# A change to a kernel

A Trainium2 kernel in Tile. Each change is traced through the code before it is run; then its result is given, and at the end why.

## The inputs

From the reference program:

~~~python
D_MODEL = 2048
BATCH = 1
SEQ = 512
DEPTH = 2
CHUNK = 64
N_META = 16
D_A = D_MODEL // 2
CONV_WIDTH = 31
H_B = 8
DH_B = D_MODEL // (2 * H_B)
D_C = D_MODEL // 8
H_IDX = 16
D_IDX = 64
TOPK_MAX = 256
Q_BLOCK = 128
N_BUCKETS = 32
MAX_DISTANCE = 128
D_MIX_EVEN = D_A + H_B * DH_B
EVEN_SPLITS = (D_A, D_A, D_A, H_B * DH_B, D_C, H_B * DH_B, H_IDX * D_IDX, D_IDX, H_IDX)
P_EVEN = sum(EVEN_SPLITS)
H_C = 16
DK_C = D_MODEL // H_C
DV_C = D_MODEL // H_C
D_REC = H_C * DK_C
N_EVEN = (DEPTH + 1) // 2
N_ODD = DEPTH // 2
RMS_EPS = 1e-6
LN_EPS = 1e-5
NEG_INF = -1e30
kernel_name = 'chunk_causal_hybrid_conv_dsa_hgrn2'
_drawn_inputs = setup_inputs
def setup_inputs(seed: int = 0) -> dict:
    key = jax.random.key(seed)
    ks = jax.random.split(key, 20)
    nrm = lambda k, shape, s: jax.random.normal(k, shape, jnp.float32) * s
    return {
        'x': nrm(ks[0], (BATCH, SEQ, D_MODEL), 1.0),
        'meta_tokens': nrm(ks[1], (N_META, D_MODEL), 1.0),
        'norm_gain': 1.0 + nrm(ks[2], (DEPTH, D_MODEL), 0.02),
        'final_norm_gain': 1.0 + nrm(ks[3], (D_MODEL,), 0.02),
        'rel_bias_table': nrm(ks[4], (N_BUCKETS, H_B), 0.5),
        'w_in_even': nrm(ks[5], (N_EVEN, D_MODEL, P_EVEN), D_MODEL ** -0.5),
        'conv_w': nrm(ks[6], (N_EVEN, CONV_WIDTH, D_A), CONV_WIDTH ** -0.5),
        'conv_b': nrm(ks[7], (N_EVEN, D_A), 0.01),
        'conv_ln_gain': 1.0 + nrm(ks[8], (N_EVEN, D_A), 0.02),
        'conv_ln_bias': nrm(ks[9], (N_EVEN, D_A), 0.01),
        'kv_norm_gain': 1.0 + nrm(ks[10], (N_EVEN, D_C), 0.02),
        'w_uk': nrm(ks[11], (N_EVEN, H_B, D_C, DH_B), D_C ** -0.5),
        'w_uv': nrm(ks[12], (N_EVEN, H_B, D_C, DH_B), D_C ** -0.5),
        'w_out_even': nrm(ks[13], (N_EVEN, D_MIX_EVEN, D_MODEL), D_MIX_EVEN ** -0.5),
        'w_in_odd': nrm(ks[14], (N_ODD, D_MODEL, 4 * D_REC), D_MODEL ** -0.5),
        'lb_logits': nrm(ks[15], (DEPTH, D_REC), 0.1),
        'rec_norm_gain': 1.0 + nrm(ks[16], (N_ODD, D_REC), 0.02),
        'w_out_odd': nrm(ks[17], (N_ODD, D_REC, D_MODEL), D_REC ** -0.5),
    }
def setup_inputs(seed=0):
    import zlib
    import numpy as np
    out = dict(_drawn_inputs(seed))
    spreads = {}
    factors = {'norm_gain': 2.893,
     'final_norm_gain': 8.64,
     'conv_b': 8.0,
     'conv_ln_gain': 31.73,
     'conv_ln_bias': 58.231,
     'kv_norm_gain': 8.0,
     'lb_logits': 8.0,
     'rec_norm_gain': 25.773}
    for name, (base, spread) in spreads.items():
        noise = np.random.default_rng([zlib.crc32(name.encode()), seed]).standard_normal(out[name].shape)
        drawn = base * np.exp(spread * noise) if base else spread * noise
        out[name] = __import__('jax').numpy.asarray(drawn.astype(out[name].dtype))
    for name, factor in factors.items():
        out[name] = (out[name] * factor).astype(out[name].dtype)
    return out
~~~

## The kernel

This version passes the check below. Parts that the changes do not touch are left out, as marked.

~~~python
import math
from contextlib import ExitStack
import numpy as np
import concourse.bass as bass
import concourse.tile as tile
from concourse import mybir
from concourse._compat import with_exitstack
F32 = mybir.dt.float32
F32R = mybir.dt.float32r
F16 = mybir.dt.float16
U8 = mybir.dt.uint8
AF = mybir.ActivationFunctionType
OP = mybir.AluOpType
AX = mybir.AxisListType.X
SEQ = 512
NM = 16
T = SEQ + NM
HT = T // 2
D = 2048
KT = D // 128
# ... lines 21 to 48 left out
V_RG = V_LL1 + 16
NV = V_RG + 16
S_KW, S_QI, S_C, S_GLU, S_GQ, S_GA = 0, 3, 1, 11, 27, 43
S_OE = 51
S_FQV = 67
S_G = S_FQV + 48
S_OO = S_G + 16
# ... lines 56 to 58 left out
def trunk_kernel(ctx: ExitStack, tc: tile.TileContext, x: bass.AP, w: bass.AP, wukv: bass.AP,
# ... lines 60 to 62 left out
    V, S, G, P, Q = nc.vector, nc.scalar, nc.gpsimd, nc.tensor, nc.sync
    def band(level):
        return tc.high_priority(level * 1000000)
    WGT, EVAC, SIDE, CONV = 5, 4, 3, 2
    consts = ctx.enter_context(tc.tile_pool(name="consts", bufs=1, side="left"))
    wpool = ctx.enter_context(tc.tile_pool(name="wpool", bufs=3, side="left"))
    main_ps = ctx.enter_context(tc.tile_pool(name="main_ps", bufs=3, space=bass.MemoryType.PSUM))
    side_ps = ctx.enter_context(tc.tile_pool(name="side_ps", bufs=3, space=bass.MemoryType.PSUM))
    dram = ctx.enter_context(tc.tile_pool(name="dram", bufs=1, space=bass.MemoryType.DRAM))
# ... lines 72 to 102 left out
    V.memset(c15, 1.5)
    eps_c = cst([128, 1], F32, "eps_c")
    V.memset(eps_c, EPS * 256 / D)
    eps_l = cst([128, 1], F32, "eps_l")
    V.memset(eps_l, LN_EPS)
    warm = main_ps.tile([128, 512], F32, name="mps", bufs=3)
    for _ in range(10):
        P.matmul(warm[:, :128], ones_d, ones_d, start=True, stop=True)
    bandc.__exit__(None, None, None)
    def col(c):
        return vec[:, c:c + 1]
    with band(CONV):
# ... lines 115 to 123 stand in the diff
        used, uh, ul = [t.rearrange("p (k m) -> p k m", m=128)[:, :, :m] for t in (w32, hi, lo)]
        halved[:] = [S.activation(uh, used, AF.Copy),
                     V.tensor_tensor(ul, used, uh.bitcast(F32), op=OP.subtract)]
        return hi, lo
    def stripe(s, X, wide=True, order=(0, 1), got=None, ring=None, m=128):
        cols = (slice(0, HT), slice(HT, T)) if wide else (slice(NM, T),)
        ring = [r or mps for r in ring or (None, None)]
        parts = [(r(), sl) for r, sl in zip(ring, cols)]
        parts = [(p[:, :sl.stop - sl.start], sl) for p, sl in parts]
        for n, half in enumerate(order):
            stripe_half(s, X, parts, n, half, got, m)
        return parts
    def mps():
        return main_ps.tile([128, 512], F32, name="mps", bufs=3)
    def stripe_half(s, X, parts, n, half, got=None, m=128):
        with band(WGT):
            hi, lo = got[s, half] if got and (s, half) in got else load_half(w[s, half])
        for o, sl in parts:
            products(o[:m], hi, lo, [[x[:, sl] for x in X[half * 8 + k]] for k in range(8)], n == 0, n == 1, m)
    def products(o, hi, lo, X, start, stop, m=128):
        issued = []
        for k, (xh, xl) in enumerate(X):
            ws = slice(k * 128, k * 128 + m)
            P.matmul(o, hi[:, ws], xh, start=start and k == 0, stop=False)
            P.matmul(o, hi[:, ws], xl, start=False, stop=False)
            issued.append(P.matmul(o, lo[:, ws], xh, start=False, stop=stop and k == len(X) - 1))
        return issued
    def evac(dst, parts, rstd):
        o = T - dst.shape[-1]
        for p, sl in parts:
            V.tensor_tensor(dst[:, sl.start - o:sl.stop - o], p[:dst.shape[0]], rstd[:dst.shape[0], sl],
                            op=OP.mult)
    def split2(hi, lo, src, scale=1.0):
        if scale == 1.0:
            S.activation(hi, src, AF.Copy)
            V.tensor_tensor(lo, src, hi.bitcast(F32), op=OP.subtract)
        else:
            S.activation(hi, src, AF.Copy, scale=scale)
            V.scalar_tensor_tensor(lo, src, scale, hi.bitcast(F32), op0=OP.mult, op1=OP.subtract)
    def split(pool, src, scale, gname="xh", lname="xl", n=T, bufs=KT):
        xh = pool.tile([128, T], F32R, name=gname, bufs=bufs)
        xl = pool.tile([128, T], F32R, name=lname, bufs=bufs)
        S.activation(xh[:, T - n:], src, AF.Identity, scale=scale)
        V.scalar_tensor_tensor(xl[:, T - n:], src, scale, xh[:, T - n:].bitcast(F32),
                               op0=OP.mult, op1=OP.subtract)
        return xh, xl
    def mean_bcast(ones, src, tmp, n=T, ring=(None, None)):
        pieces = []
        step = HT if n == T else n
        for o in range(0, n, step):
            p = (ring[len(pieces)] or ps1)()
            for j, s in enumerate(src):
                P.matmul(p[:, :step], ones, s[:, o:o + step], start=j == 0, stop=j == len(src) - 1)
            pieces.append((p[:, :step], slice(o, o + step)))
        return pieces
    def rstd_from(pieces, dst, eps, tmp=None, scale=1.0, eps_s=None):
        for p, sl in pieces:
            S.activation(dst[:, sl], p, AF.Ln, bias=eps, scale=scale)
            S.activation(dst[:, sl], dst[:, sl], AF.Exp, scale=-0.5)
            if tmp is not None:
                t = tmp[:, sl]
                S.activation(t, dst[:, sl], AF.Square)
                V.scalar_tensor_tensor(t, p, eps_s, t, op0=OP.add, op1=OP.mult)
                S.activation(t, t, AF.Identity, scale=-0.5 * scale, bias=c15)
                V.tensor_tensor(dst[:, sl], dst[:, sl], t, op=OP.mult)
    FORM = {1: "B11", 2: "B21", 3: "B22", 4: "T4", 5: "N1", 6: "N2", 7: "T3"}
    wsum = {}
    def sum_step(what, m, pair):
        a = {11: w[pair[0], 0], 12: w[pair[0], 1], 21: w[pair[1], 0], 22: w[pair[1], 1]}
        if what == "copy":
            dst = wsum[pair, m] = dram.tile([128, 1024], F32, name=f"ws{pair[0]}_{m}")
            src = {7: a[11], 5: a[21], 6: wsum.get((pair, 5)), 3: wsum.get((pair, 6))}[m]
            return (Q if m in (5, 7) and pair in EPAIRS else G).dma_start(dst, src)
        src = {7: a[21], 5: a[22], 6: a[11], 3: a[12]}[m]
        return G.dma_start(wsum[pair, m], src, accum_op=OP.add, max_dma_last_dim=4096)
    def product_weights(pair, m):
        return {1: w[pair[0], 0], 2: w[pair[0], 1], 4: w[pair[1], 1]}[m] if m in (1, 2, 4) else wsum[pair, m]
    EPAIRS = [(S_OE + i, S_OE + 8 + i) for i in range(8)]
    OPAIRS = [(S_OO + 2 * i, S_OO + 2 * i + 1) for i in range(8)]
    plain_steps = [("copy", m, pr) for pr in EPAIRS for m in (7, 5)]
    steps = [(what, m, pr) for g in (0, 4)
             for what, m in (("add", 7), ("add", 5), ("copy", 6), ("add", 6), ("copy", 3), ("add", 3))
# ... lines 206 to 222 stand in the diff
    def some_steps(todo, n, behind):
        with tc.issue_after(behind.ins):
            for _ in range(min(n, len(todo))):
                sum_step(*todo.pop(0))
    def paced_steps(todo, n, src, pool):
        if not todo:
            return
        with band(SIDE):
            p = pool.tile([128, 1], F32, name="pace", bufs=1)
# ... lines 232 to 242 stand in the diff
    def et(shape, dt, name, bufs):
        return epools[EROLE.get(name, "es")].tile(shape, dt, name=name, bufs=bufs)
    for role in ("em", "ec", "es", "ek", "ei"):
        eopen[role] = tc.tile_pool(name=role, bufs=2, side="right")
        epools[role] = eopen[role].__enter__()
    E = epools["ek"]
    spares = [0]
    def spare():
        spares[0] += 1
        return epools["ei"].tile([128, T], F32R, name=("kih", "kil")[spares[0] % 2], bufs=1).bitcast(F32)
    X0 = []
    first = {}
    xin = []
    last = {}
    def in_turn(queue, make):
        with ExitStack() as turn:
            if queue in last:
                turn.enter_context(tc.issue_after(last[queue].ins))
            last[queue] = make()
    def split_tile(k):
        place = ("z", 8) if k < 8 else STAGE[k - 8]
        hin = et([128, T], F32, *place) if place else spare()
        Q.dma_start(hin, x[k])
        xh = r1p.tile([128, T], F32R, name="xh", bufs=KT)
        xl = r1p.tile([128, T], F32R, name="xl", bufs=KT)
        g = col(V_G0 + k)
        in_turn("a", lambda: S.activation(xh, hin, AF.Identity, scale=g))
        in_turn("v", lambda: V.scalar_tensor_tensor(xl, hin, g, xh.bitcast(F32), op0=OP.mult, op1=OP.subtract))
        X0.append((xh, xl))
        xin.append(hin)
    def split_weights(s, half, part=None):
        m = KWM if s == S_KW else 128
        if part in (None, 0):
            w32 = wpool.tile([128, 1024], F32, name="w32", bufs=4)
            if s == S_KW:
                hi, lo = [et([128, 5, 128], F32, *(("Vt", 3), ("pt", 2))[half]).rearrange("p a b -> p (a b)")
                          .bitcast(F32R) for _ in range(2)]
            else:
                hi, lo = [wpool.tile([128, 1040], F32R, name=n, bufs=3)[:, :1024] for n in ("wh", "wl")]
            first[s, half] = hi, lo
            raw[s, half] = w32
        hi, lo = first[s, half]
        w32 = raw[s, half]
# ... lines 286 to 309 left out
    for k in range(KT):
        xh, xl = X0[k]
# ... lines 312 to 320 left out
    with band(EVAC):
        for k in range(KT):
# ... lines 323 to 327 left out
            else:
                sq = et([128, T], F32, "sq", 3)
# ... lines 330 to 334 left out
    ps = kwp
# ... lines 336 to 340 left out
    for j in range(2):
        ps = c0p if j == 0 else stripe(S_C + 1, X0, got=first, ring=(ps1, ps1))
# ... lines 343 to 345 left out
        with band(SIDE):
            sq = et([128, T], F32, "sq", 3)
# ... lines 348 to 390 left out
    def load_keys_values(pr):
        with band(WGT):
            kvw.append(E.tile([128, 1024], F32, name="kvw", bufs=1))
            Q.dma_start(kvw[0], wukv[pr])
    def keys_values(pr):
# ... lines 396 to 399 left out
        for hh in range(2):
            Kh = et([128, T], F32, "Kh", 3)
            for half in range(2):
                sl = slice(half * HT, half * HT + HT)
# ... lines 404 to 435 left out
    def scores(j):
        ps = stripe(S_QI + j, X0, wide=False)
# ... lines 438 to 441 left out
        lo, up = slice(0, 64), slice(64, 128)
# ... lines 443 to 474 left out
    def glu(i):
        ps = stripe(S_GLU + 2 * i, X0)
# ... lines 477 to 481 left out
        ps = stripe(S_GLU + 2 * i + 1, X0)
# ... lines 483 to 496 left out
    def gate(s, dst, X, rstd, wide=True):
        ps = stripe(s, X, wide=wide)
# ... lines 499 to 523 left out
        S.activation(L, L, AF.Exp, bias=st[:, 0:1], scale=-1.0, accum_out=st[:, 2:3])
        V.reciprocal(st[:, 3:4], st[:, 2:3])
        S.activation(L, L, AF.Identity, scale=st[:, 3:4])
# ... lines 527 to 543 left out
    def attend(h, qh, gb, Kh, Vt):
        o = pso()
        both = E.tile([128, 2 * T], F32R, name=("uh", "ul")[h % 2], bufs=1)
# ... lines 547 to 601 left out
    def head(h):
# ... lines 603 to 611 left out
        ps = stripe(S_GQ + 2 * h + 1, X0)
# ... lines 613 to 626 left out
    def layer_norm():
        with band(CONV):
# ... lines 629 to 636 left out
            for i in range(8):
# ... lines 638 to 640 left out
                else:
                    sq = et([128, T], F32, "sq", 3)
# ... lines 643 to 647 left out
    for step in EVEN:
        what, i = step[0], int(step[1:])
# ... lines 650 to 656 left out
    for i in range(8):
# ... lines 658 to 661 left out
        with band(SIDE):
# ... lines 663 to 665 left out
            th = et([128, T], F32, "gt", 3)
# ... lines 667 to 674 left out
    keep = ctx.enter_context(tc.tile_pool(name="keep", bufs=1, side="left", reuse_waits="tile"))
# ... lines 676 to 680 left out
        hi, lo = [xfp.tile([128, HT], F32R, name=n, bufs=24) for n in ("fh", "fl")]
# ... lines 682 to 696 left out
                hl = [r1p.tile([128, T], F32R, name=n, bufs=KT) for n in ("xh", "xl")]
# ... lines 698 to 707 left out
    rstd1 = keep.tile([128, T], F32, name="rstd1", bufs=1)
    halves_of = [et([128, T], F32, "acc", 2), et([128, T], F32, "acc", 2)]
    X1 = [None] * KT
    squared = [0]
    def residual(n):
# ... lines 713 to 715 left out
        G.dma_start(C[n], x[n])
    def finish1(n):
        X1[n] = split(r1p, C[n], col(V_G1 + n))
        G.dma_start(h1d[n], C[n])
        squared[0] += 1
        if squared[0] == 1:
            S.activation(rstd1, C[n], AF.Square)
            return None
        sq = et([128, T], F32, "sq", 3)
        act = S.activation(sq, C[n], AF.Square)
        V.tensor_tensor(rstd1, rstd1, sq, op=OP.add)
        return act
    with band(EVAC):
# ... lines 729 to 731 left out
        for n in range(8, KT):
            residual(n)
    us = [halves_of[p // 2][:, p % 2 * HT:(p % 2 + 1) * HT] for p in range(8)]
    turns = [(p, m) for m in (2, 3, 1, 6, 5, 7, 4) for p in range(8)]
    for at, (pr, m) in enumerate(turns):
        u, c0, c1 = us[pr], C[pr], C[8 + pr]
        o = (mps if at % 7 < 3 else ps1)()[:, :HT]
        with band(WGT):
            hi, lo = strassen_weights(EPAIRS[pr], m)
        products(o, hi, lo, forms0[FORM[m]], True, True)
        with band(EVAC):
            if m == 2:
                V.tensor_tensor(c0[:, LT], c0[:, LT], o, op=OP.add)
            elif m == 3:
# ... lines 746 to 757 stand in the diff
                V.tensor_tensor(c0[:, RT], c0[:, RT], o, op=OP.add)
                V.tensor_tensor(c1[:, RT], c1[:, RT], o, op=OP.subtract)
                finish1(pr)
            elif m == 7:
                V.tensor_tensor(u, u, o, op=OP.add)
                both = c1.rearrange("p (c t) -> p c t", c=2)
                V.tensor_tensor(both, both, u[:, None, :].to_broadcast([128, 2, HT]), op=OP.subtract)
            else:
                V.tensor_tensor(c1[:, LT], c1[:, LT], o, op=OP.subtract)
                last = finish1(8 + pr)
    with band(EVAC):
        with tc.issue_after(last.ins):
            S.preload_act_table_set("natural_log_exp_and_others")
        rstd_from(mean_bcast(ones_d, [rstd1], None), rstd1, eps_r)
# ... lines 772 to 775 left out
    HS = SEQ // 2
    def on_tile(k, wide=False):
        t = hp.tile([128, T if k in (12, 14) else SEQ], F32, name=f"on{k}", bufs=1)
        return t if wide else t[:, :SEQ]
    gp = tc.tile_pool(name="gp", bufs=2, side="left", reuse_waits="tile")
    gpp = gp.__enter__()
    halfs = slice(NM, NM + HS), slice(NM + HS, T)
    gforms = {name: [] for name in FORM.values()}
    for k in range(8):
        for name, j, c in (("B11", k, 0), ("B21", 8 + k, 0), ("B22", 8 + k, 1)):
            gforms[name].append([t[:, halfs[c]] for t in X1[j]])
    def gate_form(name, src, scale):
        hi, lo = [gpp.tile([128, HS], F32R, name=n, bufs=32) for n in ("gh", "gl")]
        S.activation(hi, src, AF.Identity, scale=scale)
        V.scalar_tensor_tensor(lo, src, scale, hi.bitcast(F32), op0=OP.mult, op1=OP.subtract)
        gforms[name].append((hi, lo))
    def gate_forms(i):
        at = (0, 2, 4)[i % 3]
        top, low = on_tile(at), on_tile(at + 1)
        for t, k in ((top, i), (low, 8 + i)):
            Q.dma_start(t, h1d[k, :, NM:])
        (a, b), (aj, bj) = [[t[:, c * HS:(c + 1) * HS] for c in range(2)] for t in (top, low)]
        g, gj = col(V_G1 + i), col(V_G1 + 8 + i)
        n1 = gpp.tile([128, HS], F32, name="n1", bufs=1)
        V.tensor_tensor(n1, a, b, op=OP.subtract)
        gate_form("N1", n1, g)
        S.activation(b, b, AF.Identity, scale=g)
        V.scalar_tensor_tensor(b, bj, gj, b, op0=OP.mult, op1=OP.subtract)
        V.scalar_tensor_tensor(a, a, g, b, op0=OP.mult, op1=OP.add)
        V.scalar_tensor_tensor(aj, aj, gj, a, op0=OP.mult, op1=OP.subtract)
        gate_form("N2", a, -1.0)
        gate_form("T3", b, 1.0)
        gate_form("T4", aj, -1.0)
    with band(SIDE):
        for i in range(8):
            gate_forms(i)
    QT = {h: on_tile(k) for h, k in zip(QHEADS, (13, 8, 9, 10, 11, 15, 6, 7))}
    def projections(h, fz, q, v):
        for j, (dst, wide) in enumerate(((fz, True), (q, False), (v, True))):
            if j == 1 and h in QT:
                continue
            ps = stripe(S_FQV + 3 * h + j, X1, wide=wide)
            with band(EVAC):
                evac(dst, ps, rstd1)
    head0 = on_tile(12, True), QT[0], on_tile(14, True)
    projections(0, *head0)
    def scaled(t):
        return V.tensor_tensor(t, t, rstd1[:, NM:], op=OP.mult)
    def q_made(h):
        with band(EVAC):
            scaled(QT[h])
            if h in QDRAM:
                Q.dma_start(qd[QDRAM.index(h)], QT[h])
    def silu_gate(t):
        with band(SIDE):
            th = gpp.tile([128, SEQ], F32, name="th", bufs=1)
            scaled(t)
# ... lines 833 to 842 stand in the diff
        act = None
        begun = set()
        for m, pr in turns:
            o = (mps if made[0] % 7 < 3 else ps1)()[:, :HS]
            with band(WGT):
# ... lines 848 to 854 stand in the diff
            done = {m2 for m2, p2 in begun if p2 == pr}
            begun.add((m, pr))
            with band(EVAC):
                if m == 1:
                    S.activation(u, o, AF.Copy)
                elif m == 2:
                    V.tensor_tensor(a, u, o, op=OP.add)
                elif m in (3, 5):
                    if done & {3, 5}:
                        V.tensor_tensor(b, b, o, op=OP.add)
                    else:
                        S.activation(b, o, AF.Copy)
                    if m == 5:
                        S.activation(bj, o, AF.Copy, scale=-1.0)
                elif m == 6:
                    V.tensor_tensor(u, u, o, op=OP.add)
                    V.tensor_tensor(b, b, u, op=OP.add)
                elif m == 7:
                    V.tensor_tensor(u, u, o, op=OP.add)
                    V.tensor_tensor(bj, bj, u, op=OP.subtract)
                else:
                    V.scalar_tensor_tensor(aj, u, -1.0, o, op0=OP.mult, op1=OP.subtract)
                if m != 4 and done | {m} >= {2, 3, 5, 6} and not done >= {2, 3, 5, 6}:
                    finished(2 * pr)
                elif m == 4:
                    act = finished(2 * pr + 1)
        return act
    def by_pass(passes):
        return [(m, pr) for ms in passes for pr in range(4) for m in ms]
    strassen(by_pass(((1, 2, 3), (5,), (6,), (7,), (4,))), QPAIRS, lambda pr: [QT[h] for h in QHEADS[2 * pr:2 * pr + 2]],
             lambda n: q_made(QHEADS[n]))
    def odd(pr):
        for h in (4 * pr + 1, 4 * pr + 3):
            if h not in QT:
                QT[h] = on_tile(h % 8 // 2)
        return QT[4 * pr + 1], QT[4 * pr + 3]
    strassen([(m, pr) for pr in range(4) for m in (1, 5, 2, 6, 3, 7, 4)], CPAIRS, odd, lambda n: q_made(2 * n + 1))
# ... lines 892 to 899 stand in the diff
    hr = tc.tile_pool(name="hr", bufs=2, side="left", reuse_waits="tile")
    hrp = hr.__enter__()
    def ht(shape, dt, name, bufs=1):
        return hrp.tile(shape, dt, name=name, bufs=bufs)
    def head_inputs(h):
        fz, v = [ht([128, T], F32, name, 2) for name in ("fz", "v")]
        if h in QT and h not in QDRAM:
            return fz, QT[h], v
        q = ht([128, SEQ], F32, "q", 3)
        if h in QT:
            G.dma_start(q, qd[QDRAM.index(h)])
# ... lines 911 to 915 left out
    with band(SIDE):
        l0, l1 = vec[:, V_LL0:V_LL0 + 16], vec[:, V_LL1:V_LL1 + 16]
        lmx = hk([128, 16], F32, "lmx")
        V.tensor_tensor(lmx, l0, l1, op=OP.max)
        loglb = hk([128, 16], F32, "loglb")
        log1m = hk([128, 16], F32, "log1m")
        V.tensor_tensor(loglb, l1, lmx, op=OP.subtract)
        V.tensor_tensor(log1m, l0, lmx, op=OP.subtract)
# ... lines 924 to 927 left out
        V.tensor_tensor(le0, le0, le1, op=OP.add)
        S.activation(le0, le0, AF.Ln)
        V.tensor_tensor(loglb, loglb, le0, op=OP.subtract)
        V.tensor_tensor(log1m, log1m, le0, op=OP.subtract)
        ones_h = hk([128, 128], F32R, "ones_h")
        S.activation(ones_h, ones_d, AF.Copy, scale=D / 128)
# ... lines 934 to 938 left out
        for i in range(2):
            pair = [hk([128, 2, SEQ], F16, f"kt{i}{c}") for c in "hl"]
# ... lines 941 to 948 left out
        S.activation(hi, src, AF.Copy, scale=scale)
        V.scalar_tensor_tensor(lo, src, scale, hi, op0=OP.mult, op1=OP.subtract)
# ... lines 951 to 954 left out
    def rec_head(h, fz, q, v):
# ... lines 956 to 958 left out
        S.activation(a, a, AF.Exp, scale=-1.0)
        S.activation(a, a, AF.Ln, bias=1.0)
        b = ht([128, T], F32, "tb", 2)
        V.scalar_tensor_tensor(b, fz, 0.0, a, op0=OP.max, op1=OP.add)
        k = ht([128, T], F32, "k", 2)
        S.activation(k, b, AF.Exp, scale=-1.0, bias=log1m[:, hc])
        V.scalar_tensor_tensor(a, fz, 0.0, a, op0=OP.min, op1=OP.subtract)
# ... lines 966 to 968 left out
        sg = ht([128, SEQ], F32, "sg", 1)
        V.tensor_scalar(sg, q, -40.0, None, op0=OP.max)
        S.activation(sg, sg, AF.Exp, scale=-1.0)
        S.activation(sg, sg, AF.Ln, bias=1.0)
        S.activation(sg, sg, AF.Exp, scale=-1.0)
        V.tensor_tensor(q, q, sg, op=OP.mult)
# ... lines 975 to 1003 left out
        for li, m in enumerate(LEVELS):
# ... lines 1005 to 1026 left out
            if m == 1:
                parts(1, 1, True, qup)
                p = key_query()
                V.tensor_tensor(A.rearrange("p b (n a) -> p b n a", a=2),
                                p.rearrange("p (a b n) -> p b n a", a=2, b=NB),
                                msk1.rearrange("p b (n a) -> p b n a", a=2).to_broadcast([128, NB, 64, 2]),
                                op=OP.mult)
                V.tensor_tensor(q, q, fb, op=OP.mult)
            V.tensor_tensor(qup, qup, halves(e[:, eo:], 1)[0].to_broadcast([128, n, m]), op=OP.mult)
            en = ht([128, elo.shape[1]], F32, f"e{m}", 2)
            V.tensor_tensor(en[:, :, None], elo, eup, op=OP.mult)
            e, eo = en, (1 if m == 8 else NM // (2 * m) if m < 8 else 0)
# ... lines 1039 to 1042 left out
        kk = ht([128, 4, 128], F32, "kk", 2)
        S.activation(kk.rearrange("p a b -> p (a b)"), p, AF.Copy, scale=KS * QS)
# ... lines 1045 to 1050 left out
        for j in range(NB):
            sl = slice(128 * j, 128 * (j + 1))
            new = ht([128, 128], F32, "st", 3)
            if j == 0:
                V.tensor_copy(new, p[:, sl])
            else:
                V.scalar_tensor_tensor(new, st, e[:, j - 1:j], p[:, sl], op0=OP.mult, op1=OP.add)
            st = new
            P.matmul(o[:, sl], st, q[:, sl], start=True, stop=False)
            P.matmul(o[:, sl], vt[:, j + 1, :], A[:, j, :], start=False, stop=True)
        sq = ht([128, SEQ], F32, "so", 1)
        S.activation(sq, o, AF.Square)
        sh = ht([128, SEQ], F32R, "sh", 1)
        S.activation(sh, sq, AF.Copy)
        sl = ht([128, SEQ], F32R, "sl", 1)
        V.tensor_tensor(sl, sq, sh.bitcast(F32), op=OP.subtract)
        rs = ht([128, SEQ], F32, "rs", 1)
        p = pst()
# ... lines 1069 to 1080 stand in the diff
        if h < 2:
            inputs[1] = inputs[1] or head_inputs(1)
        else:
            inputs[h] = head_inputs(h)
# ... lines 1085 to 1159 stand in the diff
    ungained = [[], []]
    tail = []
    def add(n, c, ps, op=OP.add):
        h2 = H2[n][:, c * HS:(c + 1) * HS]
        with tc.issue_after(tail[-1].ins) if tail else ExitStack():
            ins = V.tensor_tensor(h2, h2, ps, op=op)
        if tail:
            tail.append(ins)
    def finish(n, c):
        cs = slice(c * HS, (c + 1) * HS)
        h2, a2 = H2[n][:, cs], acc2[:, cs]
        done[c] += 1
        sq = last = None
        if done[c] == 1:
            S.activation(a2, h2, AF.Square)
        else:
            sq = tmp()
            last = S.activation(sq, h2, AF.Square)
            if done[c] < KT:
                with tc.issue_after(tail[-1].ins) if tail else ExitStack():
                    ins = V.tensor_tensor(a2, a2, sq, op=OP.add)
                if tail:
                    tail.append(ins)
        if done[c] < KT - 1:
            S.activation(h2, h2, AF.Identity, scale=col(V_GF + n))
        else:
            ungained[c].append(n)
        if done[c] == KT:
            pending.append((sq, last))
    def final(c, behind=None):
        sq, last = pending.pop()
        tk = slice(c * HS, (c + 1) * HS)
        if c == 0:
            with tc.issue_after(last.ins):
                S.preload_act_table_set("natural_log_exp_and_others")
        p = pso()[:, :HS]
        with tc.issue_after(behind.ins) if behind else ExitStack():
            P.matmul(p, ones_d, acc2[:, tk], start=True, stop=False)
        P.matmul(p, ones_d, sq, start=False, stop=True)
        rs = tmp()
        S.activation(rs, p, AF.Ln, bias=eps_r)
        rsp = ps1()[:, :HS]
        S.activation(rsp, rs, AF.Exp, scale=-0.5)
        at = 0
        for g, size in enumerate((1, 1, 2, 2, 2, 2, 2, 2, 2) if c else (2,) * 8):
            if c == 0:
                o = r1p.tile([128, T], F32R, name=("xh", "xl")[g % 2], bufs=KT).bitcast(F32)
            elif g < 2:
                o = gt2()
            elif g < 4:
                o = wpool.tile([128, 1024], F32, name="w32", bufs=4)
            else:
                o = wpool.tile([128, 1040], F32R, name=("wh", "wl")[g % 2], bufs=3)[:, :1024].bitcast(F32)
            o = o[:, :size * HS].rearrange("p (n t) -> p n t", n=size)
            with tc.issue_after(tail[-1].ins) if c == 0 and g else ExitStack():
                for i in range(size):
                    if at + i in ungained[c]:
                        tail.append(V.scalar_tensor_tensor(o[:, i, :], H2[at + i][:, tk], col(V_GF + at + i), rsp,
                                                           op0=OP.mult, op1=OP.mult))
                    else:
                        tail.append(V.tensor_tensor(o[:, i, :], H2[at + i][:, tk], rsp, op=OP.mult))
            Q.dma_start(out[at:at + size, :, tk].rearrange("n p t -> p n t"), o)
# ... lines 1222 to 1268 stand in the diff
                finish(n0, 1)
            else:
                add(n1, 0, o, OP.subtract)
                finish(n1, 0)
            if at in (len(turns) - 3, len(turns) - 1):
                next(scaled)
    with band(EVAC):
        list(final(1))
def _bucket(d):
    n = np.abs(d)
    b = np.minimum(n, 8)
    for lim in (12, 16, 23, 32, 46, 64, 91):
        b = b + (n >= lim)
    return b + 16 * (d > 0)
def _layout(inputs):
# ... lines 1284 to 1286 left out
    a["x"] = np.ascontiguousarray(h.T).reshape(KT, 128, T)
    we, wo = f["w_in_even"][0], f["w_in_odd"][0]
    e = {}
    at = 0
    for name, size in (("glu_v", 1024), ("glu_g", 1024), ("gate_a", 1024), ("q", 1024), ("c", 256),
                       ("gate_b", 1024), ("qi", 1024), ("kw", 80)):
        e[name] = we[:, at:at + size]
        at += size
# ... lines 1295 to 1297 left out
    order = [("kw", 0)] + [("c", j) for j in range(2)] + [("qi", j) for j in range(8)]
    for i in range(8):
        order += [("glu_g", i), ("glu_v", i)]
    for i in range(8):
        order += [("gate_b", i), ("q", i)]
    order += [("gate_a", i) for i in range(8)] + [("oe", i) for i in range(16)]
    for i in range(16):
        order += [("of", i), ("oq", i), ("oi", i)]
    order += [("og", i) for i in range(16)] + [("oo", i) for i in range(16)]
    assert len(order) == NS
# ... lines 1308 to 1337 left out
def kernel(**inputs):
# ... lines 1339 to 1344 left out
    for name in _ORDER:
        arrays[f"in_{name}_dram"] = lay[name]
        args.append(nc.dram_tensor(f"in_{name}_dram", lay[name].shape,
                                   mybir.dt.from_np(lay[name].dtype), kind="ExternalInput").ap())
    args.append(nc.dram_tensor("out_0_dram", (KT, 128, SEQ), F32, kind="ExternalOutput").ap())
# ... lines 1350 to 1354 left out
~~~

## The check

Each version is built for the chip and then run in the instruction-level simulator with its race detector on. The run must end, and the outputs must be finite and agree with the reference within bounds. A version can fail by a data race, a semaphore race, a deadlock, NaN or inf, wrong values, a read of memory that it has not written, or a refusal by the build. The simulator fills memory that was never written with NaN and refuses most reads of bytes that still belong to an earlier tile. Tile gives a tile its slot at its first write; tiles of one tag take their slots in the order in which the code first writes them, while other ready work may be reordered; a deadlock over slots is found when the kernel is built.

## Change 1, to the kernel above

~~~diff
--- before.py
+++ after.py
@@ -115,9 +115,13 @@
         V.tensor_scalar(vec[:, V_CW:V_CB], vec[:, V_CW:V_CB], 0.5, None, op0=OP.mult)
         V.tensor_scalar(vec[:, V_RG:V_RG + 16], vec[:, V_RG:V_RG + 16], 0.5, None, op0=OP.mult)
     loaded, halved = [], []
-    def load_half(src, pool=wpool, names=("wh", "wl"), bufs=3, m=128):
+    def load_half(src, pool=wpool, names=("wh", "wl"), bufs=3, m=128, plus=None):
         w32 = wpool.tile([128, 1024], F32, name="w32", bufs=4)
         loaded[:] = [Q.dma_start(w32, src)]
+        if plus is not None:
+            more = wpool.tile([128, 1024], F32, name="w32", bufs=4)
+            Q.dma_start(more, plus)
+            V.tensor_tensor(w32, w32, more, op=OP.add)
         wide = 1024 + 16 * (pool is wpool)
         hi = pool.tile([128, wide], F32R, name=names[0], bufs=bufs)[:, :1024]
         lo = pool.tile([128, wide], F32R, name=names[1], bufs=bufs)[:, :1024]
@@ -206,17 +210,18 @@
              for pr in EPAIRS[g:g + 4]]
     QHEADS = tuple(range(0, 16, 2))
     QPAIRS, CPAIRS = [[tuple(S_FQV + 3 * h + 1 for h in (i + c, i + c + 2)) for i in range(0, 16, 4)] for c in range(2)]
-    QDRAM = (8, 10, 12, 14) + tuple(range(1, 16, 2))
-    GPAIRS = [(S_G + 2 * i, S_G + 2 * i + 1) for i in range(5)]
+    QDRAM = (4, 6, 8, 10, 12, 14) + tuple(range(1, 16, 2))
+    GPAIRS = [(S_G + 2 * i, S_G + 2 * i + 1) for i in range(8)]
     gsteps = [(what, m, pr) for group in (QPAIRS, CPAIRS)
               for what, m in (("copy", 7), ("copy", 5), ("add", 7), ("add", 5),
                               ("copy", 6), ("add", 6), ("copy", 3), ("add", 3))
               for pr in group]
     lsteps = [(what, m, pr)
-              for group in (GPAIRS[:4], GPAIRS[4:])
               for what, m in (("copy", 5), ("copy", 7), ("add", 5), ("add", 7),
                               ("copy", 6), ("add", 6), ("copy", 3), ("add", 3))
-              for pr in group]
+              for pr in GPAIRS[:4]]
+    lsteps += [(what, m, pr) for pr in GPAIRS[4:]
+               for what, m in (("copy", 5), ("copy", 7), ("add", 5), ("add", 7), ("copy", 6), ("add", 6))]
     osteps = [(what, m, pr) for pr in OPAIRS
               for what, m in (("copy", 7), ("copy", 5), ("add", 7), ("add", 5),
                               ("copy", 6), ("add", 6), ("copy", 3), ("add", 3))]
@@ -232,11 +237,13 @@
             S.activation(p, src[:, :1], AF.Copy)
             some_steps(todo, n, G.memset(p, 0.0))
     def strassen_weights(pair, m):
+        if m == 3 and pair in GPAIRS[4:]:
+            return load_half(wsum[pair, 6], plus=w[pair[0], 1])
         return load_half(product_weights(pair, m))
     bdram = dram.tile([HB, 16, BL], F32, name="bdram")
     mbd = dram.tile([HB, 128, T], F32, name="mbd")
     h1d = dram.tile([KT, 128, T], F32, name="h1d")
-    gd = dram.tile([2, 128, SEQ], F32, name="gd")
+    gd = dram.tile([8, 128, SEQ], F32, name="gd")
     qd = dram.tile([len(QDRAM), 128, SEQ], F32, name="qd")
     r1p = ctx.enter_context(tc.tile_pool(name="r1", bufs=KT, side="left", reuse_waits="tile"))
     epools, eopen = {}, {}
@@ -746,12 +753,12 @@
                 V.tensor_tensor(c0[:, RT], c0[:, RT], o, op=OP.add)
             elif m == 1:
                 S.activation(u, o, AF.Copy)
-                if pr % 3 == 1:
+                if pr % 2 == 1:
                     paced_steps(lsteps, 1, o, epools["ec"])
                 V.tensor_tensor(c0[:, LT], c0[:, LT], o, op=OP.add)
             elif m == 6:
                 V.tensor_tensor(u, u, o, op=OP.add)
-                if pr % 3 == 2:
+                if pr % 2 == 0:
                     paced_steps(lsteps, 1, o, epools["ec"])
                 V.tensor_tensor(c0[:, RT], c0[:, RT], u, op=OP.add)
             elif m == 5:
@@ -833,10 +840,16 @@
             act = S.activation(th, t, AF.Tanh, scale=0.5)
             V.scalar_tensor_tensor(t, th, 1.0, t, op0=OP.add, op1=OP.mult)
         return act
+    kept = {}
+    def kept_pair(pr):
+        if pr not in kept:
+            kept[pr] = [on_tile(k) for k in ((9, 10), (11, 15))[pr % 2]]
+        return kept[pr]
     def gate_kept(n):
-        act = silu_gate(late_gates[n])
+        t = kept[n // 2][n % 2]
+        act = silu_gate(t)
         with band(SIDE):
-            Q.dma_start(gd[n], late_gates[n])
+            Q.dma_start(gd[n], t)
         return act
     made = [0]
     def strassen(turns, pairs, results, finished):
@@ -848,7 +861,7 @@
                 hi, lo = strassen_weights(pairs[pr], m)
             made[0] += 1
             products(o, hi, lo, gforms[FORM[m]], True, True)
-            if made[0] % 3 == 2:
+            if made[0] % 5 in (1, 4):
                 paced_steps(lsteps, 1, o, gpp)
             (a, b), (aj, bj) = [[t[:, c * HS:(c + 1) * HS] for c in range(2)] for t in results(pr)]
             u = aj
@@ -892,8 +905,7 @@
     ON = [on_tile(h) for h in range(8)]
     strassen(by_pass(((1, 2), (5,), (6,), (3,), (7,), (4,))), GPAIRS, lambda pr: ON[2 * pr:2 * pr + 2],
              lambda n: silu_gate(ON[n]))
-    late_gates = [on_tile(k) for k in (11, 15)]
-    act = strassen([(m, 0) for m in (1, 2, 5, 6, 3, 7, 4)], GPAIRS[4:], lambda pr: late_gates, gate_kept)
+    act = strassen([(m, pr) for pr in range(4) for m in (1, 5, 2, 6, 3, 7, 4)], GPAIRS[4:], kept_pair, gate_kept)
     with band(SIDE), tc.issue_after(act.ins):
         S.preload_act_table_set("natural_log_exp_and_others")
     gp.__exit__(None, None, None)
@@ -1069,12 +1081,8 @@
         P.matmul(p, ones_h, sh, start=True, stop=False)
         P.matmul(p, ones_h, sl, start=False, stop=True)
         rstd_from([(p, slice(0, SEQ))], rs, eps_r)
-        if h < 10:
-            V.tensor_tensor(sq, o, rs, op=OP.mult)
-            V.scalar_tensor_tensor(ON[h], sq, col(V_RG + h), ON[h], op0=OP.mult, op1=OP.mult)
-        else:
-            ON.append(on_tile(h))
-            V.tensor_tensor(ON[h], o, rs, op=OP.mult)
+        V.tensor_tensor(sq, o, rs, op=OP.mult)
+        V.scalar_tensor_tensor(ON[h], sq, col(V_RG + h), ON[h], op0=OP.mult, op1=OP.mult)
         return cleared
     inputs = [head0] + [None] * 15
     for h in range(16):
@@ -1085,75 +1093,69 @@
         fz, q, v = inputs[h]
         if h:
             projections(h, fz, q, v)
-        if h in (8, 9):
+        if h >= 8:
             ON.append(on_tile(h))
             G.dma_start(ON[h], gd[h - 8])
         with band(SIDE):
             cleared = rec_head(h, fz, q, v)
         some_steps(osteps, 4, cleared)
+    forms = {f: [None] * 8 for f in FORM.values()}
+    shared = {}
+    def form(name, i, src, pool=r1p):
+        if pool is not r1p:
+            both = pool.tile([128, 2 * HS], F32R, name=f"{name}{i}", bufs=1)
+            hi, lo = both[:, :HS], both[:, HS:]
+        else:
+            if i % 2 == 0:
+                shared[name] = [r1p.tile([128, T], F32R, name=n, bufs=KT) for n in ("xh", "xl")]
+            hi, lo = [t[:, i % 2 * HS:(i % 2 + 1) * HS] for t in shared[name]]
+        split2(hi, lo, src)
+        forms[name][i] = hi, lo
+    def quarter(h, c):
+        return ON[h][:, c * HS:(c + 1) * HS]
+    with band(EVAC):
+        for i in range(8):
+            form("B11", i, quarter(i, 0))
+    with band(SIDE):
+        for i in range(8):
+            if i % 2 == 0:
+                both = ht([128, SEQ], F32, "sg", 1)
+            n1 = both[:, i % 2 * HS:(i % 2 + 1) * HS]
+            V.tensor_tensor(n1, quarter(i, 0), quarter(i, 1), op=OP.subtract)
+            form("N1", i, n1)
+    parked = [r1p.tile([128, T], F32R, name=("xh", "xl")[pr % 2], bufs=KT).bitcast(F32) for pr in range(8)]
+    U, W5 = [[t[:, c * HS:(c + 1) * HS] for t in parked] for c in range(2)]
+    for pr, m in [(pr, 1) for pr in range(8)] + [(pr, 5) for pr in range(6)]:
+        o = mps()[:, :HS]
+        with band(WGT):
+            hi, lo = strassen_weights(OPAIRS[pr], m)
+        products(o, hi, lo, forms[FORM[m]], True, True)
+        with band(EVAC):
+            S.activation((U if m == 1 else W5)[pr], o, AF.Copy)
+    with band(SIDE):
+        for i in range(8):
+            a, b, aj, bj = [quarter(h, c) for h in (i, 8 + i) for c in range(2)]
+            form("B21", i, aj)
+            V.tensor_tensor(b, bj, b, op=OP.subtract)
+            V.scalar_tensor_tensor(a, b, -1.0, a, op0=OP.mult, op1=OP.subtract)
+            V.scalar_tensor_tensor(aj, a, -1.0, aj, op0=OP.mult, op1=OP.subtract)
     hs.__exit__(None, None, None)
     hr.__exit__(None, None, None)
     fp = ctx.enter_context(tc.tile_pool(name="fp", bufs=2, side="left", reuse_waits="tile"))
     def tmp():
         return fp.tile([128, HS], F32, name="t", bufs=3)
-    forms = {f: [None] * 8 for f in FORM.values()}
-    late = {}
-    def early_form(name, i, src):
-        both = fp.tile([128, 2 * HS], F32R, name=f"{name}{i}", bufs=1)
-        hi, lo = both[:, :HS], both[:, HS:]
-        split2(hi, lo, src)
-        forms[name][i] = hi, lo
-    def late_form(name, i):
-        if i % 2 == 0:
-            late[name] = [r1p.tile([128, T], F32R, name=n, bufs=KT) for n in ("xh", "xl")]
-        sl = slice(i % 2 * HS, (i % 2 + 1) * HS)
-        hi, lo = [t[:, sl] for t in late[name]]
-        h, c = {"B22": (8, 1), "T3": (0, 1), "N2": (0, 0), "T4": (8, 0)}[name]
-        split2(hi, lo, ON[h + i][:, c * HS:(c + 1) * HS])
-        forms[name][i] = hi, lo
+    def gt2():
+        return fp.tile([128, 2 * SEQ], F32, name="gt2", bufs=2)
     H2 = [None] * KT
-    def residual2(pr):
+    def residual2(pr, queue):
         with band(WGT), tc.issue_after(loaded[0].ins):
             for n in (2 * pr, 2 * pr + 1):
-                H2[n] = fp.tile([128, SEQ], F32, name="h2", bufs=2) if pr == 0 else on_tile(n - 2)
-                Q.dma_start(H2[n], h1d[n, :, NM:])
-    def gt2():
-        return fp.tile([128, 2 * SEQ], F32, name="gt2", bufs=2)
-    def gate_on(h, ps):
-        t = gt2()
-        g, th = t[:, :SEQ], t[:, SEQ:]
-        with band(EVAC):
-            evac(g, ps, rstd1)
-            S.activation(th, g, AF.Tanh, scale=0.5)
-            V.scalar_tensor_tensor(g, th, 1.0, g, op0=OP.add, op1=OP.mult)
-        with band(SIDE):
-            V.scalar_tensor_tensor(ON[h], ON[h], col(V_RG + h), g, op0=OP.mult, op1=OP.mult)
-    def quarters_of(i):
-        return [ON[i][:, c * HS:(c + 1) * HS] for c in range(2)]
-    def quarters(i):
-        return quarters_of(i) + quarters_of(8 + i)
-    def forms_of_both(i):
-        a, b, aj, bj = quarters(i)
-        early_form("B21", i, aj)
-        V.tensor_tensor(b, bj, b, op=OP.subtract)
-        V.scalar_tensor_tensor(a, b, -1.0, a, op0=OP.mult, op1=OP.subtract)
-        V.scalar_tensor_tensor(aj, a, -1.0, aj, op0=OP.mult, op1=OP.subtract)
-    with band(SIDE):
-        for i in range(8):
-            early_form("B11", i, quarters_of(i)[0])
-        for i in range(8):
-            a, b = quarters_of(i)
-            n1 = tmp()
-            V.tensor_tensor(n1, a, b, op=OP.subtract)
-            early_form("N1", i, n1)
-    for i in range(8):
-        if i > 1:
-            gate_on(8 + i, stripe(S_G + 8 + i, X1, wide=False, order=(0, 1) if i < 7 else (1, 0)))
-        if i == 6:
-            residual2(0)
-        with band(SIDE):
-            forms_of_both(i)
-    waiting = [(name, i) for name in ("N2", "T3", "B22", "T4") for i in range(8)]
+                H2[n] = fp.tile([128, SEQ], F32, name="h2", bufs=8) if pr < 4 else on_tile(n - 2)
+                queue.dma_start(H2[n], h1d[n, :, NM:])
+    for pr in range(4):
+        residual2(pr, G)
+    waiting = [(name, i, h + i, c, pool) for name, h, c, pool in
+               (("N2", 0, 0, r1p), ("T3", 0, 1, r1p), ("B22", 8, 1, fp), ("T4", 8, 0, fp)) for i in range(8)]
     pending = []
     acc2 = keep.tile([128, T], F32, name="rstd1", bufs=1)[:, :SEQ]
     done = [0, 0]
@@ -1222,47 +1224,49 @@
             at += size
             if c == 0 and g % 2:
                 yield
-    turns = [(pr, m) for ms in ((1, 5, 2), (6,), (7,), (3,), (4,)) for pr in (0, 1) for m in ms]
-    turns += [(pr, m) for pr in range(2, 6) for m in (1, 5, 2, 6, 7, 3, 4)]
-    turns += [(pr, m) for m in (1, 6, 7, 2, 4, 5, 3) for pr in (6, 7)]
-    U = {}
+    turns = [(pr, m) for m in (2, 6, 7, 3, 4) for pr in range(4)]
+    turns += [(pr, m) for pr in (4, 5) for m in (2, 6, 7, 3, 4)]
+    turns += [(pr, m) for m in (6, 7, 2, 4, 5, 3) for pr in (6, 7)]
     for at, (pr, m) in enumerate(turns):
         n0, n1 = 2 * pr, 2 * pr + 1
         o = (mps if at % 7 < 3 else ps1)()[:, :HS]
         with band(WGT):
             hi, lo = strassen_weights(OPAIRS[pr], m)
-        if (at + 2 < len(turns)) and turns[at + 2][1] == 1:
-            residual2(turns[at + 2][0])
-        if at > 1:
-            with band(SIDE), tc.issue_after(halved[0].ins), tc.issue_after(halved[1].ins):
-                for _ in range(min(3, len(waiting))):
-                    late_form(*waiting.pop(0))
+        if at + 2 < len(turns) and turns[at + 2][0] > 3 and H2[2 * turns[at + 2][0]] is None:
+            residual2(turns[at + 2][0], Q)
+        with band(SIDE), tc.issue_after(halved[0].ins), tc.issue_after(halved[1].ins):
+            for _ in range(min(3, len(waiting))):
+                name, i, h, c, pool = waiting.pop(0)
+                form(name, i, quarter(h, c), pool)
         issued = products(o, hi, lo, forms[FORM[m]], True, True)
+        u, w5 = U[pr], W5[pr]
         with band(EVAC):
-            if m == 1:
-                u = U[pr] = fp.tile([128, HS], F32, name="u", bufs=2)
-                S.activation(u, o, AF.Copy)
+            if m == 2:
+                if pr < 6:
+                    add(n0, 0, u)
                 add(n0, 0, o)
+                finish(n0, 0)
             elif m == 5:
                 add(n0, 1, o)
                 add(n1, 1, o, OP.subtract)
-                if pr >= 6:
-                    finish(n1, 1)
+                finish(n1, 1)
                 if pr == 6:
                     scaled = final(0, issued[5])
                     next(scaled)
                     next(scaled)
-            elif m == 2:
-                add(n0, 0, o)
-                finish(n0, 0)
             elif m == 6:
-                V.tensor_tensor(U[pr], U[pr], o, op=OP.add)
-                add(n0, 1, U[pr])
+                if pr < 6:
+                    add(n0, 1, w5)
+                else:
+                    add(n0, 0, u)
+                V.tensor_tensor(u, u, o, op=OP.add)
+                add(n0, 1, u)
             elif m == 7:
-                V.tensor_tensor(U[pr], U[pr], o, op=OP.add)
+                V.tensor_tensor(u, u, o, op=OP.add)
                 h2 = H2[n1].rearrange("p (c t) -> p c t", c=2)
-                V.tensor_tensor(h2, h2, U[pr][:, None, :].to_broadcast([128, 2, HS]), op=OP.subtract)
+                V.tensor_tensor(h2, h2, u[:, None, :].to_broadcast([128, 2, HS]), op=OP.subtract)
                 if pr < 6:
+                    add(n1, 1, w5, OP.subtract)
                     finish(n1, 1)
             elif m == 3:
                 add(n0, 1, o)
~~~

### Trace

1. The diff, in order.
 - `load_half` gains `plus`: a second `w32` tile, a Q DMA into it, and a VectorE add.
 - `QDRAM` gains heads 4 and 6. `GPAIRS` grows from 5 to 8, and `lsteps` is reshaped with no "3" sums for `GPAIRS[4:]`.
 - `strassen_weights` special-cases m=3 for the late pairs; `gd` grows to 8 rows.
 - Pacing of `lsteps` changes in the even turns and in `strassen`.
 - `kept_pair`/`gate_kept` replace `late_gates`, on tags on9, on10, on11, on15.
 - `rec_head` always multiplies by the gate, and heads 8..15 reload it from `gd`.
 - The odd output forms move: B11, N1, B21, N2, T3 to r1p tags xh/xl, and B22, T4 to fp. `parked` (8 tiles of xh/xl) holds U and W5. Products m=1 and six of m=5 move ahead of the turn loop.
 - `h2` gets 8 slots in fp, `u` and the forms' old fp tags go, and the turns are reordered.

2. `plus`: does it form the right weight? The dropped steps were copy 3 from `wsum[pair, 6]`, then add 3 of `a[12]`, which is `w[pair[0], 1]`. The new call is `load_half(wsum[pair, 6], plus=w[pair[0], 1])`, the same sum. `more` has its DMA as writer before the add reads it; the operands are F32 in SBUF. Two of four `w32` slots are taken together, and neither load depends on a later tile. Closed.

3. `lsteps`: is each sum traced before its load? There are now 4*8 + 4*6 = 56 steps.
 - The old printed calls: 5 in the even turns, 19 over `made` 1..56, and 10 over 57..86, so 34 before the m=3 load at `made` 89, which needs 40. At least 6 more steps therefore come from left-out lines; call that number K, K >= 6.
 - New: the even turns give 4+4 = 8; `made % 5 in (1, 4)` gives 23 over 1..56, so 31+K. m=3 of the first group starts at 73, when 31+6+K >= 32.
 - Late pair pr loads m=6 at 88+7pr and needs 38+6pr steps. For pr=3 that is `made` 109 and 56 steps: 31+11+9+K = 51+K >= 57. For pr=2, at 102, 50 are needed and 49+K are there. Closed.

4. `kept_pair`: whose bytes were on9, on10, on11, on15? `QT` zips QHEADS with (13, 8, 9, 10, 11, 15, 6, 7), so they belong to heads 4, 6, 8, 10. All four heads are now in `QDRAM`, so `q_made` writes them to `qd`, and `head_inputs` reads them back into tag q. Pair 2 reuses on9/on10 after pair 0's DMAs into `gd`.
 For late order (1, 5, 2, 6, 3, 7, 4), m=5 writes b and bj first, m=2 writes a from u, m=6 adds u to b, and m=3 adds o to b and calls `finished(2 * pr)`. After that only aj and bj are touched. `gate_kept` then stores rows 2pr and 2pr+1, and head h reads `gd[h - 8]`, which matches gates 8..15. This hunk holds.

5. `rec_head`: `ON[h]` exists for h>=8 because `ON.append(on_tile(h))` and the G DMA precede it. The gain is `V_RG`, halved at the start, against a gate of (tanh+1)*t. Consistent.

6. fp space: 48 KiB of old form tiles become 32 KiB (B22, T4: 16 tiles of 2 KiB); `h2` grows from 4 to 16 KiB, and `u` (2 KiB) goes. Smaller in sum.

7. The xh/xl tags have `bufs=KT`, 16 slots each. X1 held all 16 of each, and it is freed once head 15's projections end. Then, in the order of first writes, per tag:
 - B11: `form` takes one xh and one xl for every even i, so 4 of each.
 - N1: 4 of each. Sum 8.
 - `parked`: `("xh", "xl")[pr % 2]` over 8, so 4 of each. Sum 12.
 - B21: 4 of each. Sum 16, full.
 Nothing blocks so far.

8. Then `waiting` gives N2 and T3 with pool r1p: 4 of each tag apiece. Which tiles can be freed for those 8?
 - B11 is read only by m=1, and all eight m=1 products precede the turn loop. It frees 4 of each, and N2, first in `waiting`, takes them.
 - T3 then needs 4 more of each. N1 is read by m=5 of pairs 6 and 7, in the last turns. B21 is read by m=2, also for pairs 6 and 7 in the last turns. N2 is read by m=6 through pair 7.
 - `parked[pr]` holds U in one half and W5 in the other, so it stays until its last reader. That reader for pr 0..5 is in m=7: `V.tensor_tensor(u, u, o, op=OP.add)`, the subtraction of u from `h2`, and `add(n1, 1, w5, OP.subtract)`. For pairs 6 and 7 U is read at m=7 too, later still.

9. Could some parked tile free before T3 is needed? The turns start (0..3, m=2), turns 0-3; (0..3, m=6), turns 4-7; (0, m=7), turn 8. At 3 pops per turn, N2 is popped at turns 0-2, T3 begins at turn 2 and ends at turn 5. Turn 8 runs `products(o, hi, lo, forms["T3"], ...)`, reading all 8 T3 entries. `parked[0]` frees only after the VectorE work on turn 8's o. So T3's first xh write waits for one of N1, B21, N2 or parked, and the earliest of these releases, parked[0], comes after a product that reads T3.

10. Can reordering break the cycle? The m=7 product reads T3 by data, and parked is read with that product's o by data. Products m=5, m=2 and m=6 of pairs 6 and 7 come from later turns. Running those ahead would need their PSUM tiles and weight tiles (`wh`/`wl`, 3 slots) out of the order of first writes, while the `wh`/`wl` rings already hold turn 8's weights before them. Even all of them together also leave m=7 of pair 0 ahead in the wh/wl order. No such way out is open: turn 8's weights take their slots, its product waits for T3, and later weights stop after three slots.

11. Remaining places, briefly: `osteps` gets 4 per head over 16 heads, 64 of 64, so m=5 weights exist before the early products. `sg` in the N1 loop is written before `form` reads it. The algebra of u and w5 (m=6 adding w5, m=7 subtracting it) matches the old m=5 additions.

12. Weighing: the weights, gates and `gd` paths hold. The xh/xl demand of N1 + B21 + N2 + parked + T3 is 20 against 16 per tag, with T3 needed before any of the others can be released. That is a cycle over slots on every schedule that the ring order allows, and it would be found while the kernel is being built. The forecast is a deadlock.

Verdict before the run: it deadlocks (chance of passing: 6 in 100).

### Result

The version deadlocked.

~~~text
DeadlockException: Deadlock detected!
Tile xh_23360 (needed by I-23362, InstActivation from kernel.py::162) is waiting for a slot of tag 'xh' (without tag= or offset=, a tile's tag is its name) of pool 'r1' (bufs=16); all of that tag's slots are held by xh_22697, xh_22706, xh_22715, xh_22724, xh_22731, xh_22733, xh_22735, xh_22737, xh_23187, xh_23199, xh_23211, xh_23223, xh_23264, xh_23270, xh_23311, xh_23354.
Tile wh_23750 (needed by I-23752, InstActivation from kernel.py::129) is waiting for a slot of tag 'wh' (without tag= or offset=, a tile's tag is its name) of pool 'wpool' (bufs=3); all of that tag's slots are held by wh_23614, wh_23659, wh_23706.
Tile w32_23894 (needed by I-23895, InstDMACopy from kernel.py::120) is waiting for a slot of tag 'w32' (without tag= or offset=, a tile's tag is its name) of pool 'wpool' (bufs=4); all of that tag's slots are held by w32_23748, w32_23786, w32_23822, w32_23858.
If the tiles on a line above must be live at the same time, raise bufs= for their tag or give some of them another tag.
  line 1354, in kernel: with _tile.TileContext(nc, schedule_with_timeline_sim=True) as tc:
~~~

## Trying a fix

Steps 7 to 10 found it: T3 is the fifth group of four in a 16-slot tag. The message's 'xh_23360' is T3's first tile. Its sixteen holders are four tiles each of N1, parked, B21 and N2; the full 'wh' and 'w32' rings are the later weights queued behind turn 8.

~~~diff
--- before.py
+++ after.py
@@ -1126,5 +1126,5 @@
     parked = [r1p.tile([128, T], F32R, name=("xh", "xl")[pr % 2], bufs=KT).bitcast(F32) for pr in range(8)]
     U, W5 = [[t[:, c * HS:(c + 1) * HS] for t in parked] for c in range(2)]
-    for pr, m in [(pr, 1) for pr in range(8)] + [(pr, 5) for pr in range(6)]:
+    for pr, m in [(pr, 1) for pr in range(8)] + [(pr, 5) for pr in range(8)]:
         o = mps()[:, :HS]
         with band(WGT):
@@ -1227,5 +1227,5 @@
     turns = [(pr, m) for m in (2, 6, 7, 3, 4) for pr in range(4)]
     turns += [(pr, m) for pr in (4, 5) for m in (2, 6, 7, 3, 4)]
-    turns += [(pr, m) for m in (6, 7, 2, 4, 5, 3) for pr in (6, 7)]
+    turns += [(pr, m) for m in (6, 7, 2, 4, 3) for pr in (6, 7)]
     for at, (pr, m) in enumerate(turns):
         n0, n1 = 2 * pr, 2 * pr + 1
@@ -1247,16 +1247,7 @@
                 add(n0, 0, o)
                 finish(n0, 0)
-            elif m == 5:
-                add(n0, 1, o)
-                add(n1, 1, o, OP.subtract)
-                finish(n1, 1)
-                if pr == 6:
-                    scaled = final(0, issued[5])
-                    next(scaled)
-                    next(scaled)
             elif m == 6:
-                if pr < 6:
-                    add(n0, 1, w5)
-                else:
+                add(n0, 1, w5)
+                if pr >= 6:
                     add(n0, 0, u)
                 V.tensor_tensor(u, u, o, op=OP.add)
@@ -1266,14 +1257,17 @@
                 h2 = H2[n1].rearrange("p (c t) -> p c t", c=2)
                 V.tensor_tensor(h2, h2, u[:, None, :].to_broadcast([128, 2, HS]), op=OP.subtract)
-                if pr < 6:
-                    add(n1, 1, w5, OP.subtract)
-                    finish(n1, 1)
+                add(n1, 1, w5, OP.subtract)
+                finish(n1, 1)
             elif m == 3:
                 add(n0, 1, o)
                 finish(n0, 1)
+                if pr == 6:
+                    scaled = final(0, issued[5])
+                    next(scaled)
+                    next(scaled)
             else:
                 add(n1, 0, o, OP.subtract)
                 finish(n1, 0)
-            if at in (len(turns) - 3, len(turns) - 1):
+            if at > len(turns) - 3:
                 next(scaled)
     with band(EVAC):
~~~

All m=5 products now precede the turns, so N1's four slots per tag free for T3, as B11's do for N2. W5 for pairs 6 and 7 fits halves already reserved, so no pool grows. `final(0)` starts after all sixteen first halves and still gets four `next` calls. The residual risk is the moved tail ordering or a hidden fault: `fp` not fitting, or another slot cycle with `h2` or the gates. Chance of passing: 77 in 100.

The patched version passed the check.

The run confirms that the slot cycle over `xh`/`xl` is gone and that no second fault stood behind it in the check; the patched version was not run on a chip. The patch cures the fault. It gives up the late m=5 products of pairs 6 and 7, so `final(0)` now comes after the m=3 product of pair 6, with one product left behind it. One detail of the cause is loose: by step 10, the held `wh` slots include turn 8's own weights.

## Why change 1 failed

The rule is in the message: a tile cannot get a slot while every slot of its tag is held. The limit of 16 comes from `bufs=KT` on the tags `xh` and `xl`.

In the kernel that passed before, B11, N1 and B21 lay in `fp`, and N2, T3, B22 and T4 took 4×4 = 16 slots of each tag.

On a chip. The build stops while the instructions are being ordered, so no program exists and nothing reaches a chip.

The trace in hindsight. One detail of step 1 is false: N2 and T3 did not move to the r1p tags, since the old `late_form` already put them on `xh`/`xl`. Nothing later rests on it. Steps 7 to 10 decided the case, and they hold.

Step 3 rests on left-out pacing calls, its K >= 6 drawn from the old code; its counts 31, 6, 11 and 9 recount right. The build stopped before running, so the first result does not settle the weights, gates and `gd` doubts of steps 2 to 5. The patched version keeps those hunks and passed with them in the simulator, though no run tested any of them alone.

To carry over. When tiles are moved onto a shared tag, list its first writes in order against `bufs`, and for each one over the limit name the last use of every tile that then holds a slot. If each such use must come after work that needs the waiting tile, the build deadlocks. Here the first ones over the limit, N2, still got B11's slots; T3 did not.
